# Two-layer hybrid transformer block: attention, gated convolution, gated feed-forward, adaptive normalisation

A Trainium2 kernel in Tile, and a series of changes to it. Each change is traced through the code, then its result is given.

The kernel keeps 512 tokens in four fp32 tiles `H` and runs two layers, each of a feed-forward, a mixer (two attention groups and a convolution) and a second feed-forward. `load_unit` brings each weight block of the feed-forwards and mixers through a two-slot `stg` tile into a `ring` tile of tag `w`, which holds a high F32R half and the remainder; the matmuls add three partial products per contraction block in PSUM. The gates and all modulation columns but `COLS[0]` and `COLS[1]`, which `pre_first` computes from `w_ada0`, are computed from `w_ada` in steps that `ffn` slips between its own instructions. `U` (`UH`, `UL`) carries the normalised, transposed activations into each `ffn` and `mixer`, and in the mixer it later carries the attention and convolution outputs. Order comes from tracked accesses to each tile and from the slots of each tag, which tiles take in the order of their first writes.

## The inputs

The reference program's inputs, by name, type and shape:

~~~text
x: float32 [1, 256, 1024]
c: float32 [1, 1024]
ctx: float32 [1, 256, 1024]
c_ctx: float32 [1024]
w_ada: float32 [2, 1024, 9216]
b_ada: float32 [2, 9216]
norm_g: float32 [2, 6, 1024]
w_in: float32 [2, 1024, 2560]
qk_g: float32 [2, 2, 64]
rpb: float32 [2, 6, 15, 31]
conv_w: float32 [2, 3, 256]
w_o: float32 [2, 1024, 1024]
ffn_wi: float32 [2, 2, 1024, 5632]
ffn_wo: float32 [2, 2, 2816, 1024]
~~~

## The kernel

This version passes the check below.

~~~python
from contextlib import ExitStack, contextmanager
import concourse.bass as bass
import concourse.tile as tile
from concourse import mybir
from concourse._compat import with_exitstack
F32 = mybir.dt.float32
F32R = mybir.dt.float32r
BF16 = mybir.dt.bfloat16
AF = mybir.ActivationFunctionType
ALU = mybir.AluOpType
AX = mybir.AxisListType
PSUM = bass.MemoryType.PSUM
DRAM = bass.MemoryType.DRAM
D = 1024
NF = 22
FGROUPS = [(0, 4), (4, 4), (8, 4), (12, 4), (16, 4), (20, 2)]
EPS = 1e-6
NEG = -1e30
@with_exitstack
def tile_hybrid_block(ctx: ExitStack, tc: tile.TileContext, xin, c2, w_ada, w_ada0, bcol, grow, gcol, win, qkg, bias_in,
                      convw, woa, wi, wo, ident, rope, out):
    nc = tc.nc
    pe, act, dve, pool, sp = nc.tensor, nc.scalar, nc.vector, nc.gpsimd, nc.sync
    const = ctx.enter_context(tc.tile_pool(name="const", bufs=1))
    stg = ctx.enter_context(tc.tile_pool(name="stg", bufs=2))
    ring = ctx.enter_context(tc.tile_pool(name="ring", bufs=8))
    upool = ctx.enter_context(tc.tile_pool(name="upool", bufs=1))
    work = ctx.enter_context(tc.tile_pool(name="work", bufs=1))
    small = ctx.enter_context(tc.tile_pool(name="small", bufs=4))
    ps_tr = ctx.enter_context(tc.tile_pool(name="ps_tr", bufs=2, space=PSUM))
    dpool = ctx.enter_context(tc.tile_pool(name="dpool", bufs=2, space=DRAM))
    I = const.tile([128, 128], F32, name="I")
    H = [const.tile([128, D], F32, name=f"H{t}") for t in range(4)]
    C2 = const.tile([128, 8, 2], F32, name="C2")
    S = const.tile([128, 8, 32], F32, name="S")
    GC = const.tile([128, 12, 8], F32, name="GC")
    ROPE = const.tile([128, 2, 2, 64], F32, name="ROPE")
    CW = const.tile([128, 2, 3, 2], F32, name="CW")
    NHALF = const.tile([128, 8], F32, name="NHALF")
    COLS = [const.tile([128, 8, 2], F32, name=f"COLS{m}") for m in range(18)]
    BC = const.tile([128, 18, 8], F32, name="BC")
    ONES = const.tile([128, 32], F32, name="ONES")
    GP = [const.tile([128, 8, 2], F32, name=f"GP{j}") for j in range(6)]
    sp.dma_start(out=C2, in_=c2)
    sp.dma_start(out=I, in_=ident)
    pool.dma_start(out=GC, in_=gcol)
    pool.dma_start(out=BC, in_=bcol)
    pool.dma_start(out=ROPE, in_=rope)
    pool.dma_start(out=CW, in_=convw)
    dve.memset(S, 0.0)
    dve.memset(NHALF, -0.5)
    dve.memset(ONES, 1.0)
    act.activation(S[:, :, 0:2], C2, AF.Silu)
    cur = {}
    @contextmanager
    def phase(name, mm_bufs, at_bufs=0, pv_bufs=0):
        with tc.tile_pool(name=name, bufs=1, reuse_waits="tile") as ph:
            with tc.tile_pool(name=name + "_ps", bufs=1, space=PSUM, reuse_waits="tile") as pp:
                cur["mm"] = lambda: pp.tile([128, 512], F32, name="mm", tag="mm", bufs=mm_bufs)
                cur["at"] = lambda: pp.tile([128, 512], F32, name="at", tag="at", bufs=at_bufs)
                cur["pv"] = lambda: pp.tile([128, 512], F32, name="pv", tag="pv", bufs=pv_bufs)
                yield ph
    def mm(out, lhsT, rhs, first, last):
        pe.matmul(out, lhsT=lhsT, rhs=rhs, start=first, stop=last)
    def load_unit(src):
        s = stg.tile([128, 1024], F32, name="stg", tag="stg")
        sp.dma_start(out=s, in_=src)
        w = ring.tile([128, 2, 1024], F32R, name="w", tag="w")
        act.copy(w[:, 0], s)
        dve.tensor_tensor(out=w[:, 1], in0=s, in1=w[:, 0].bitcast(F32), op=ALU.subtract)
        return w
    def rstd(ss, n, w=1):
        m = small.tile([128, w], F32, name="rm", tag=f"rm{w}")
        dve.tensor_scalar(out=m, in0=ss, scalar1=1.0 / n, scalar2=EPS, op0=ALU.mult, op1=ALU.add)
        r = small.tile([128, w], F32, name="rr", tag=f"rr{w}")
        pool.tensor_tensor(out=r, in0=m, in1=NHALF[:, 0:w], op=ALU.pow)
        return r
    gates = {}
    def set_cols(m, k0, nk, src):
        l, mi = divmod(m, 9)
        dve.tensor_tensor(out=COLS[m][:, k0:k0 + nk], in0=src,
                          in1=BC[:, m, k0:k0 + nk].unsqueeze(2).to_broadcast([128, nk, 2]), op=ALU.add)
        if mi % 3 == 1:
            gi = 6 * l + 2 * (mi // 3)
            dve.scalar_tensor_tensor(
                out=GP[3 * l + mi // 3][:, k0:k0 + nk], in0=COLS[m][:, k0:k0 + nk], scalar=1.0,
                in1=GC[:, gi, k0:k0 + nk].unsqueeze(2).to_broadcast([128, nk, 2]), op0=ALU.add, op1=ALU.mult)
    def ada_quarter(ph, qd):
        pb = cur["mm"]()
        p = pb[:, 0:128]
        for kp in range(4):
            s = ph.tile([128, 2, 2, 256], F32, name="adas", tag="adas", bufs=8)
            sp.dma_start(out=s.rearrange("p a b c -> p (a b c)"), in_=w_ada0[qd, kp])
            for k2 in range(2):
                kt = 2 * kp + k2
                for j in range(4):
                    mm(p[32 * j:32 * j + 32], S[:, kt], s[:, k2, j // 2, 128 * (j % 2):128 * (j % 2) + 128],
                       kt == 0, kt == 7)
        R = work.tile([128, 2, 512], F32, name="grow", tag="grow")[:, 0]
        act.copy(R[:, 0:128], p)
        pt = ps_tr.tile([128, 4, 128], F32, name="ptr", tag="ptr")
        pe.transpose(pt[:, 0], R[:, 0:128], I)
        pv = pt[:, 0].rearrange("p (m q r) -> p m q r", m=2, q=2)
        for m in range(2):
            set_cols(m, 2 * qd, 2, pv[:, m, :, 0:2])
    ada_acc = {}
    def ada_step(ph, m, kt):
        l, mi = divmod(m, 9)
        s = ph.tile([128, 1024], F32, name="adas", tag="adas", bufs=2)
        sp.dma_start(out=s, in_=w_ada[l, 128 * kt:128 * kt + 128, 1024 * mi:1024 * mi + 1024])
        if kt == 0:
            ada_acc[m] = ph.tile([128, 2, 1024], F32, name="acc", tag="acc")
        acc = ada_acc[m]
        for v in range(2):
            if m == 17 and v == 1:
                continue
            if kt == 0:
                dve.tensor_scalar(out=acc[:, v], in0=s, scalar1=S[:, kt, v:v + 1], scalar2=None, op0=ALU.mult)
            else:
                dve.scalar_tensor_tensor(out=acc[:, v], in0=s, scalar=S[:, kt, v:v + 1], in1=acc[:, v],
                                         op0=ALU.mult, op1=ALU.add)
    def ada_finish(ph, m):
        l, mi = divmod(m, 9)
        acc = ada_acc.pop(m)
        gate = mi % 3 == 2
        rows = work.tile([128, 2, 512], F32, name="grow", tag="grow")
        R = rows[:, 0]
        if gate:
            sp.dma_start(out=rows, in_=grow[3 * l + mi // 3])
        p = ps_tr.tile([128, 4, 128], F32, name="ptr", tag="ptr")
        pf = p.rearrange("p a b -> p (a b)")
        for j in range(4):
            hf, v = divmod(j, 2)
            mm(pf[32 * j:32 * j + 32], ONES, acc[:, 0 if m == 17 else v, 512 * hf:512 * hf + 512], True, True)
        if gate:
            dve.tensor_tensor(out=R, in0=pf, in1=R, op=ALU.add)
            dve.scalar_tensor_tensor(out=R, in0=R, scalar=1.0 if mi == 5 else 0.5, in1=rows[:, 1],
                                     op0=ALU.mult, op1=ALU.mult)
            dr = dpool.tile([4, 512], F32, name="dr", tag="dr")
            pool.dma_start(out=dr, in_=R.rearrange("(j r) c -> j r c", r=32)[:, 0])
            gates[m] = dr
        else:
            act.copy(R, pf)
            pt = ps_tr.tile([128, 4, 128], F32, name="ptr", tag="ptr")
            for b in range(4):
                pe.transpose(pt[:, b], R[:, 128 * b:128 * b + 128], I)
            pv = pt.rearrange("p b (h v r) -> p h b v r", h=2, v=2)
            for hf in range(2):
                set_cols(m, 4 * hf, 4, pv[:, hf, :, :, 0])
    ada_todo = []
    for m in range(2, 18):
        for kt in range(8):
            ada_todo.append((lambda ph, m=m, kt=kt: ada_step(ph, m, kt)))
        ada_todo.append((lambda ph, m=m: ada_finish(ph, m)))
    ada_done = [0]
    def ada_to(ph, n):
        while ada_done[0] < min(n, len(ada_todo)):
            ada_todo[ada_done[0]](ph)
            ada_done[0] += 1
    def load_gate(l, mi, nv):
        G = work.tile([128, 2, 1024], F32, name="G", tag="G")
        dr = gates.pop(9 * l + mi)
        for v in range(nv):
            pool.dma_start(out=G[:, v].rearrange("p (h c) -> p h c", h=2),
                           in_=bass.AP(tensor=dr.tensor, offset=dr.offset + 512 * v, ap=[[0, 128], [1024, 2], [1, 512]]))
        return G
    def sumsq(src, n):
        j = work.tile([128, 1024], BF16, name="junk", tag="junk")
        ss = small.tile([128, 1], F32, name="ss", tag="ss", bufs=12)
        act.activation(j[:, 0:n], src, AF.Square, accum_out=ss)
        return ss
    UH = upool.tile([128, 8, 512], F32R, name="Uh")
    UL = upool.tile([128, 8, 512], F32R, name="Ul")
    def new_u():
        return UH, UL
    def normed_t(t):
        r = rstd(sumsq(H[t], D), D)
        xn = work.tile([128, 1024], F32, name="xn", tag="xn")
        act.activation(xn, H[t], AF.Copy, scale=r)
        for hb in range(2):
            pt = ps_tr.tile([128, 4, 128], F32, name="ptr", tag="ptr")
            for b in range(4):
                k = 4 * hb + b
                pe.transpose(pt[:, b], xn[:, 128 * k:128 * k + 128], I)
            yield hb, pt
    def pre(t, l, j, U):
        v = 0 if t < 2 else 1
        gs = COLS[9 * l + 3 * j]
        gp = GP[3 * l + j]
        uf = work.tile([128, 8, 128], F32, name="uf", tag="uf")
        c = slice(128 * t, 128 * t + 128)
        for hb, pt in normed_t(t):
            for b in range(4):
                k = 4 * hb + b
                g, sh = gp[:, k, v:v + 1], gs[:, k, v:v + 1]
                if hb == 0:
                    act.activation(uf[:, k], pt[:, b], AF.Identity, scale=g, bias=sh)
                else:
                    dve.tensor_scalar(out=uf[:, k], in0=pt[:, b], scalar1=g, scalar2=sh, op0=ALU.mult, op1=ALU.add)
            ks = slice(4 * hb, 4 * hb + 4)
            act.copy(U[0][:, ks, c], uf[:, ks])
            dve.tensor_tensor(out=U[1][:, ks, c], in0=uf[:, ks], in1=U[0][:, ks, c].bitcast(F32), op=ALU.subtract)
    def pre_first(ph):
        U = new_u()
        XT = ph.tile([128, 8, 512], F32, name="XT", tag="XT")
        for t in (2, 3, 0, 1):
            for hb, pt in normed_t(t):
                act.copy(XT[:, 4 * hb:4 * hb + 4, 128 * t:128 * t + 128], pt)
        for qd in range(4):
            ada_quarter(ph, qd)
            uf = work.tile([128, 8, 128], F32, name="uf", tag="uf")
            uv = uf.rearrange("p (k c) t -> p k (c t)", k=2)
            ks = slice(2 * qd, 2 * qd + 2)
            for k2 in range(2):
                k = 2 * qd + k2
                for v in range(2):
                    c = slice(256 * v, 256 * v + 256)
                    dve.tensor_scalar(out=uv[:, k2, c], in0=XT[:, k, c], scalar1=GP[0][:, k, v:v + 1],
                                      scalar2=COLS[0][:, k, v:v + 1], op0=ALU.mult, op1=ALU.add)
            act.copy(U[0][:, ks], uv)
            dve.tensor_tensor(out=U[1][:, ks], in0=uv, in1=U[0][:, ks].bitcast(F32), op=ALU.subtract)
        return U
    def post(t, yg, ss0, ss1):
        ss = small.tile([128, 1], F32, name="sst", tag="sst")
        dve.tensor_tensor(out=ss, in0=ss0, in1=ss1, op=ALU.add)
        r = rstd(ss, D)
        w = D // len(yg)
        for i, y in enumerate(yg):
            h = H[t][:, w * i:w * i + w]
            dve.scalar_tensor_tensor(out=h, in0=y, scalar=r, in1=h, op0=ALU.mult, op1=ALU.add)
    def ffn(ph, l, i, U, tiles, after, ada_target, mode):
        mi = 2 if i == 0 else 8
        lo_c, n_c = 128 * min(tiles), 128 * len(tiles)
        ys, sss, acts = {}, {}, {}
        ada0 = ada_done[0]
        def load_up(fs):
            return {(f, u): load_unit(wi[l, i, f, u]) for f in fs for u in range(2)}
        def up(fs, ws, segs, c0, n):
            pss = {(f, u): cur["mm"]() for f in fs for u in range(2)}
            for k0, nk, s0, sn in segs:
                for f in fs:
                    for u in range(2):
                        w = ws[f, u]
                        po = pss[f, u][:, s0 - c0:s0 - c0 + sn]
                        for kt in range(k0, k0 + nk):
                            wh = w[:, 0, 128 * kt:128 * kt + 128]
                            wl = w[:, 1, 128 * kt:128 * kt + 128]
                            mm(po, wh, U[0][:, kt, s0:s0 + sn], kt == 0, False)
                            mm(po, wh, U[1][:, kt, s0:s0 + sn], False, False)
                            mm(po, wl, U[0][:, kt, s0:s0 + sn], False, kt == 7)
            for f in fs:
                sg = ph.tile([128, 512], F32, name="sg", tag="sg")
                act.activation(sg[:, 0:n], pss[f, 0][:, 0:n], AF.Silu)
                dve.tensor_tensor(out=sg[:, 0:n], in0=pss[f, 1][:, 0:n], in1=sg[:, 0:n], op=ALU.mult)
                if f not in acts:
                    acts[f] = ph.tile([128, 2, 512], F32R, name="a", tag="a", bufs=6)
                a = acts[f]
                c = slice(c0 - lo_c, c0 - lo_c + n)
                act.copy(a[:, 0, c], sg[:, 0:n])
                ins = dve.tensor_tensor(out=a[:, 1, c], in0=sg[:, 0:n], in1=a[:, 0, c].bitcast(F32), op=ALU.subtract)
                if c0 == lo_c and 3 <= f < 20:
                    with tc.issue_after(ins.ins):
                        ada_to(ph, ada0 + (ada_target - ada0) * (f - 2) // 17)
        def up_all(fs, mode=""):
            if mode == "k":
                segs = [(2 * qd, 2, lo_c, n_c) for qd in range(4)]
            elif mode == "tok":
                segs = [(0, 8, 256, 256), (0, 8, 0, 256)]
            else:
                segs = [(0, 8, lo_c, n_c)]
            up(fs, load_up(fs), segs, lo_c, n_c)
        def load_down(f0, nf, hf):
            return [load_unit(wo[l, i, (f0 + fp) // 2, hf]) for fp in range(0, nf, 2)]
        def down(f0, nf, wu, parts, first, last):
            for part in parts:
                ps = {x: cur["mm"]() for x in part}
                for f in range(nf):
                    for t, hf in part:
                        if hf not in wu:
                            wu[hf] = load_down(f0, nf, hf)
                        p = ps[t, hf]
                        c = 128 * t - lo_c
                        ah, al = acts[f0 + f][:, 0, c:c + 128], acts[f0 + f][:, 1, c:c + 128]
                        wh = wu[hf][f // 2][:, 0, 512 * (f % 2):512 * (f % 2) + 512]
                        wl = wu[hf][f // 2][:, 1, 512 * (f % 2):512 * (f % 2) + 512]
                        mm(p, ah, wh, f == 0, False)
                        mm(p, al, wh, False, False)
                        mm(p, ah, wl, False, f == nf - 1)
                for t, hf in part:
                    p = ps[t, hf]
                    if t not in ys:
                        ys[t] = ph.tile([128, 1024], F32, name="y", tag="y", bufs=4)
                    y = ys[t][:, 512 * hf:512 * hf + 512]
                    if first:
                        act.copy(y, p)
                    else:
                        dve.tensor_tensor(out=y, in0=p, in1=y, op=ALU.add)
                    if last:
                        sss[t, hf] = sumsq(y, 512)
                        dve.tensor_tensor(out=y, in0=y, in1=G[0][:, 0 if t < 2 else 1, 512 * hf:512 * hf + 512], op=ALU.mult)
                        if hf == 1:
                            post(t, [ys[t]], sss[t, 0], sss[t, 1])
                            after(t)
        G = []
        up_all([0, 1, 2], mode)
        up_all([3])
        for g, (f0, nf) in enumerate(FGROUPS[:-1]):
            f1 = f0 + nf
            if f1 < 20:
                up_all([f1, f1 + 1])
            elif len(tiles) == 4:
                wup = load_up([20, 21])
                up([20, 21], wup, [(0, 8, 256, 256)], 256, 256)
            else:
                up_all([20, 21])
            down(f0, nf, {}, [[(t, hf)] for hf in range(2) for t in tiles], g == 0, False)
            if f1 < 20:
                up_all([f1 + 2, f1 + 3])
        G.append(load_gate(l, mi, 1 if len(tiles) == 2 else 2))
        wu = {}
        if len(tiles) == 4:
            down(20, 2, wu, [[(2, 0), (2, 1)], [(3, 0), (3, 1)]], False, True)
            up([20, 21], wup, [(0, 8, 0, 256)], 0, 256)
            down(20, 2, wu, [[(t, hf) for t in (0, 1) for hf in range(2)]], False, True)
        else:
            down(20, 2, wu, [[(0, 0), (0, 1)], [(1, 0), (1, 1)]], False, True)
    def mixer(ph, l, U, after):
        full = l == 0
        order = (2, 3, 0, 1)
        GT = ph.tile([128, 8, 64], F32, name="GT", tag="GT")
        for h0, nh, row in ((0, 6, 2 * l), (6, 2, 2 * l + 1)):
            sp.dma_start(out=GT[:, h0:h0 + nh],
                         in_=bass.AP(tensor=qkg.tensor, offset=qkg.offset + 64 * row, ap=[[0, 128], [0, nh], [1, 64]]))
        dve.tensor_scalar(out=GT[:, 0:6], in0=GT[:, 0:6], scalar1=0.125, scalar2=None, op0=ALU.mult)
        V = ph.tile([128, 4, 512], F32, name="V", tag="V")
        QK = ph.tile([128, 4, 512], F32, name="QK", tag="QK")
        KB = ph.tile([128, 3, 512], F32, name="KB", tag="KB")
        QB = ph.tile([128, 3, 512], F32, name="QB", tag="QB")
        def tm_block(u0, t, ws, c0=0):
            p = cur["mm"]()
            c = slice(128 * t, 128 * t + 128)
            for kt in range(8):
                uh, ul = U[0][:, kt, c], U[1][:, kt, c]
                o = 512 * (kt % 2)
                wh = ws[kt // 2][:, 0, o + c0:o + 512]
                wl = ws[kt // 2][:, 1, o + c0:o + 512]
                mm(p[:, c0:512], uh, wh, kt == 0, False)
                mm(p[:, c0:512], ul, wh, False, False)
                mm(p[:, c0:512], uh, wl, False, kt == 7)
            return p
        wv = [load_unit(win[l, j]) for j in range(4)]
        wqk = [load_unit(win[l, 4 + j]) for j in range(4)]
        def token_block(t):
            p = tm_block(0, t, wv)
            act.copy(V[:, t], p)
            h0 = 0 if (full or t < 2) else 6
            nh = 8 - h0
            p = tm_block(4, t, wqk, 64 * h0)
            pv = p.rearrange("p (h d) -> p h d", d=64)[:, h0:8]
            sq = ph.tile([128, 8, 64], F32, name="sq", tag="t2", bufs=4)
            act.activation(sq[:, h0:8], pv, AF.Square)
            ss = small.tile([128, 8], F32, name="ss8", tag="ss8")
            dve.tensor_reduce(out=ss[:, 0:nh], in_=sq[:, h0:8], op=ALU.add, axis=AX.X)
            r = rstd(ss[:, 0:nh], 64, nh)
            qn = ph.tile([128, 8, 64], F32, name="qn", tag="t2", bufs=4)
            dve.tensor_tensor(out=qn[:, h0:8], in0=pv, in1=r.unsqueeze(2).to_broadcast([128, nh, 64]), op=ALU.mult)
            dve.tensor_tensor(out=qn[:, h0:8], in0=qn[:, h0:8], in1=GT[:, h0:8], op=ALU.mult)
            if t < 2:
                m1 = ph.tile([128, 8, 64], F32, name="m1", tag="t2", bufs=4)
                dve.tensor_tensor(out=m1, in0=qn, in1=ROPE[:, t, 0:1].to_broadcast([128, 8, 64]), op=ALU.mult)
                m2 = sq
                qv = qn.rearrange("p h (a s f) -> p (h a) s f", a=2, s=2)
                mv = m2.rearrange("p h (a s f) -> p (h a) s f", a=2, s=2)
                sv = ROPE[:, t, 1].rearrange("p (a s f) -> p a s f", a=2, s=2)
                for s in range(2):
                    dve.tensor_tensor(
                        out=mv[:, :, s].rearrange("p (h a) f -> p h a f", a=2),
                        in0=qv[:, :, 1 - s].rearrange("p (h a) f -> p h a f", a=2),
                        in1=sv[:, :, s].unsqueeze(1).to_broadcast([128, 8, 2, 16]), op=ALU.mult)
                dve.tensor_tensor(out=qn, in0=m1, in1=m2, op=ALU.add)
            pt = ps_tr.tile([128, 4, 128], F32, name="ptr", tag="ptr")
            j0 = h0 // 2
            for j in range(j0, 4):
                pe.transpose(pt[:, j], qn[:, 2 * j:2 * j + 2].rearrange("p h d -> p (h d)"), I)
            act.copy(QK[:, j0:4, 128 * t:128 * t + 128], pt[:, j0:4])
        def fm_tile(idx, c0, n):
            w = load_unit(win[l, idx])
            p = cur["mm"]()
            for kt in range(8):
                wh = w[:, 0, 128 * kt:128 * kt + 128]
                wl = w[:, 1, 128 * kt:128 * kt + 128]
                mm(p[:, 0:n], wh, U[0][:, kt, c0:c0 + n], kt == 0, False)
                mm(p[:, 0:n], wh, U[1][:, kt, c0:c0 + n], False, False)
                mm(p[:, 0:n], wl, U[0][:, kt, c0:c0 + n], False, kt == 7)
            return p
        nq = 512 if full else 256
        oa = work.tile([128, 2, 512], F32, name="uf", tag="uf")
        ob = ph.tile([128, 512], F32, name="ob", tag="ob")
        oc = work.tile([128, 2, 512], F32, name="xn", tag="xn")
        od = work.tile([128, 4, 256], F32, name="grow", tag="grow")
        b0 = 256 if full else 0
        O = []
        def of(mk, c):
            if mk < 2:
                return oa[:, mk, c]
            if mk == 2:
                return ob[:, c]
            if mk < 6:
                return od[:, mk - 3, c.start - b0:c.stop - b0]
            return oc[:, mk - 6, c]
        def split_o(dst, src):
            act.copy(O[0][dst], src)
            dve.tensor_tensor(out=O[1][dst], in0=src, in1=O[0][dst].bitcast(F32), op=ALU.subtract)
        def fm_b():
            for j in range(3):
                p = fm_tile(8 + j, 0, 512)
                act.copy(KB[:, j], p)
                p = fm_tile(11 + j, 0, nq)
                act.activation(QB[:, j, 0:nq], p[:, 0:nq], AF.Copy, scale=0.125)
        def fm_conv():
            for ct in range(2):
                px = fm_tile(14 + 3 * ct, 0, nq)
                cx = ph.tile([128, 512], F32, name="cx", tag="t2", bufs=4)
                act.copy(cx[:, 0:nq], px[:, 0:nq])
                pc = fm_tile(15 + 3 * ct, 0, nq)
                ns = nq // 256
                z = ph.tile([128, 2, 258], F32, name="z", tag="z")
                dve.memset(z, 0.0)
                dve.tensor_tensor(out=z[:, 0:ns, 1:257], in0=pc[:, 0:nq].rearrange("p (s t) -> p s t", t=256),
                                  in1=cx[:, 0:nq].rearrange("p (s t) -> p s t", t=256), op=ALU.mult)
                o = oc[:, ct]
                ov = o[:, 0:nq].rearrange("p (s t) -> p s t", t=256)
                dve.tensor_scalar(out=ov, in0=z[:, 0:ns, 0:256], scalar1=CW[:, l, 0, ct:ct + 1], scalar2=None,
                                  op0=ALU.mult)
                dve.scalar_tensor_tensor(out=ov, in0=z[:, 0:ns, 1:257], scalar=CW[:, l, 1, ct:ct + 1], in1=ov,
                                         op0=ALU.mult, op1=ALU.add)
                dve.scalar_tensor_tensor(out=ov, in0=z[:, 0:ns, 2:258], scalar=CW[:, l, 2, ct:ct + 1], in1=ov,
                                         op0=ALU.mult, op1=ALU.add)
                pb = fm_tile(16 + 3 * ct, 0, nq)
                dve.tensor_tensor(out=o[:, 0:nq], in0=pb[:, 0:nq], in1=o[:, 0:nq], op=ALU.mult)
        def unit(q, k, k0, nk, bias):
            p = cur["at"]()
            ps = p[:, 0:nk]
            mm(ps, q, k, True, True)
            nmx = small.tile([128, 1], F32, name="nmx", tag="nmx")
            P = ph.tile([128, 512], F32, name="P", tag="P", bufs=3)
            if bias is None:
                dve.tensor_reduce(out=nmx, in_=ps, op=ALU.max, axis=AX.X, negate=True)
                src = ps
            else:
                dve.tensor_tensor_reduce(out=P[:, 0:nk], in0=ps, in1=bias, op0=ALU.add, op1=ALU.max, scale=1.0,
                                         scalar=NEG, accum_out=nmx)
                dve.tensor_scalar(out=nmx, in0=nmx, scalar1=-1.0, scalar2=None, op0=ALU.mult)
                src = P[:, 0:nk]
            sm = small.tile([128, 1], F32, name="sm", tag="sm")
            act.activation(P[:, 0:nk], src, AF.Exp, bias=nmx, accum_out=sm)
            rs = small.tile([128, 1], F32, name="rs", tag="rs")
            dve.reciprocal(rs, sm)
            dve.tensor_scalar(out=P[:, 0:nk], in0=P[:, 0:nk], scalar1=rs, scalar2=None, op0=ALU.mult)
            pt = ps_tr.tile([128, 4, 128], F32, name="ptr", tag="ptr")
            nb = nk // 128
            for b in range(nb):
                pe.transpose(pt[:, b], P[:, 128 * b:128 * b + 128], I)
            PT = ph.tile([128, 4, 128], F32, name="PT", tag="PT", bufs=3)
            act.copy(PT[:, 0:nb], pt[:, 0:nb])
            return PT
        def pair(A, j, qt):
            lat = qt < 2
            k0, nk = (0, 512) if lat else (256, 256)
            pts = []
            for b in range(2):
                r = slice(64 * b, 64 * b + 64)
                qs = slice(128 * qt, 128 * qt + 128)
                if A:
                    pts.append(unit(QK[r, j, qs], QK[r, 3, k0:k0 + nk], k0, nk, None))
                else:
                    bias = None
                    if lat:
                        h = 2 * j + b
                        bias = ph.tile([128, 512], F32, name="bias", tag="bias", bufs=2)
                        pool.memset(bias[:, 256:512], 0.0)
                        pool.dma_start(out=bias[:, 0:256], in_=bias_in[l, h, qt])
                    pts.append(unit(QB[r, j, qs], KB[r, j, k0:k0 + nk], k0, nk, bias))
            pb = cur["pv"]()
            po = pb[:, 0:128]
            for kb in range(nk // 128):
                t = k0 // 128 + kb
                for b in range(2):
                    vc = 64 * b if A else 128 + 64 * (2 * j + b)
                    mm(po[64 * b:64 * b + 64], V[:, t, vc:vc + 64], pts[b][:, kb], kb == 0, kb == nk // 128 - 1)
            mk = j if A else 3 + j
            qs = slice(128 * qt, 128 * qt + 128)
            if O:
                split_o((slice(None), mk, qs), po)
            else:
                act.copy(of(mk, qs), po)
        def attend(A, qts):
            for j in range(3):
                for qt in qts:
                    pair(A, j, qt)
        def convert(c0, mks):
            c = slice(c0, c0 + 256)
            for mk in mks:
                split_o((slice(None), mk, c), of(mk, c))
        for t in (2, 3):
            token_block(t)
        if full:
            attend(True, (2, 3))
        for t in (0, 1):
            token_block(t)
        fm_b()
        attend(True, (0, 1))
        if full:
            attend(False, (2, 3))
            fm_conv()
            O.extend(new_u())
            convert(256, range(8))
            attend(False, (0, 1))
            convert(0, (0, 1, 2, 6, 7))
        else:
            attend(False, (0, 1))
            fm_conv()
            O.extend(new_u())
            convert(0, range(8))
        G = load_gate(l, 5, 2 if full else 1)
        wo_u = [[load_unit(woa[l, hf, kp]) for kp in range(4)] for hf in range(2)]
        for t in (order if full else (0, 1)):
            yg, sss = [], []
            for hf in range(2):
                p = cur["mm"]()
                c = slice(128 * t, 128 * t + 128)
                for k in range(8):
                    o = 512 * (k % 2)
                    w = wo_u[hf][k // 2]
                    wh, wl = w[:, 0, o:o + 512], w[:, 1, o:o + 512]
                    mm(p, O[0][:, k, c], wh, k == 0, False)
                    mm(p, O[1][:, k, c], wh, False, False)
                    mm(p, O[0][:, k, c], wl, False, k == 7)
                sss.append(sumsq(p, 512))
                y = ph.tile([128, 512], F32, name="yg", tag="t2", bufs=4)
                dve.tensor_tensor(out=y, in0=p, in1=G[:, 0 if t < 2 else 1, 512 * hf:512 * hf + 512], op=ALU.mult)
                yg.append(y)
            post(t, yg, *sss)
            after(t)
    def chain(l, j):
        box = []
        def after(t):
            if not box:
                box.append(new_u())
            pre(t, l, j, box[0])
        return box, after
    for t in (2, 3, 0, 1):
        sp.dma_start(out=H[t], in_=xin[128 * t:128 * t + 128])
    with phase("st", 6) as ph:
        U = pre_first(ph)
    order = (2, 3, 0, 1)
    box, after = chain(0, 1)
    with phase("ffn", 6) as ph:
        ffn(ph, 0, 0, U, order, after, 54, "k")
    box2, after = chain(0, 2)
    with phase("mix", 3, 2, 1) as ph:
        mixer(ph, 0, box[0], after)
    box, after = chain(1, 0)
    with phase("ffn", 6) as ph:
        ffn(ph, 0, 1, box2[0], order, after, 90, "tok")
    box2, after = chain(1, 1)
    with phase("ffn", 6) as ph:
        ffn(ph, 1, 0, box[0], order, after, 144, "tok")
    box, after = chain(1, 2)
    with phase("mix", 3, 2, 1) as ph:
        mixer(ph, 1, box2[0], after)
    def store(t):
        sp.dma_start(out=out[128 * t:128 * t + 128], in_=H[t])
    with phase("ffn", 6) as ph:
        ffn(ph, 1, 1, box[0], (0, 1), store, 144, "")
def kernel(**inputs):
    import numpy as np
    import concourse.bacc as bacc
    from concourse.bass_utils import run_bass_kernel_spmd
    a = {k: np.asarray(v) for k, v in inputs.items()}
    f32 = np.float32
    arrays = {}
    arrays["xin"] = np.concatenate([a["x"][0], a["ctx"][0]], axis=0)
    arrays["c2"] = np.stack([a["c"][0], a["c_ctx"]], axis=-1).reshape(8, 128, 2).transpose(1, 0, 2)
    arrays["w_ada"] = a["w_ada"]
    first = a["w_ada"][0, :, 0:2048].reshape(4, 2, 128, 2, 4, 256)
    arrays["w_ada0"] = first.transpose(4, 0, 2, 1, 3, 5).reshape(4, 4, 128, 1024)
    arrays["bcol"] = a["b_ada"].reshape(18, 8, 128).transpose(2, 0, 1)
    grow = np.zeros((6, 2, 2, 32, 2, 512), f32)
    for l in range(2):
        for i in range(3):
            m = 1024 * (3 * i + 2)
            grow[3 * l + i, :, :, 0, 0] = a["b_ada"][l, m:m + 1024].reshape(2, 1, 512)
            grow[3 * l + i, :, :, 0, 1] = a["norm_g"][l, 2 * i + 1].reshape(2, 1, 512)
    arrays["grow"] = grow.reshape(6, 128, 2, 512)
    arrays["gcol"] = a["norm_g"].reshape(12, 8, 128).transpose(2, 0, 1)
    w_in = a["w_in"]
    r = np.arange
    heads = [0, 3, 1, 4, 2, 5]
    cols_qk = np.concatenate([r(64 * h, 64 * h + 64) for h in heads] + [r(768, 896)])
    cols_v = np.concatenate([r(896, 1024), r(1408, 1792)])
    win = np.empty((2, 20, 128, 1024), f32)
    for l in range(2):
        for u0, cols in ((0, cols_v), (4, cols_qk)):
            win[l, u0:u0 + 4] = w_in[l][:, cols].reshape(4, 2, 128, 512).transpose(0, 2, 1, 3).reshape(4, 128, 1024)
        starts = [1024, 1152, 1280, 384, 512, 640, 1792, 2304, 2048, 1920, 2432, 2176]
        for j, c0 in enumerate(starts):
            win[l, 8 + j] = w_in[l][:, c0:c0 + 128].reshape(8, 128, 128).transpose(1, 0, 2).reshape(128, 1024)
    arrays["win"] = win
    arrays["qkg"] = a["qk_g"].reshape(4, 64)
    q = np.arange(256)
    qr, qc, kr, kc = q[:, None] // 64, q[:, None] % 64, q[None] // 64, q[None] % 64
    cs = np.clip(qc - 8, 0, 48)
    inside = (kc >= cs) & (kc < cs + 16)
    bias = a["rpb"][:, :, kr - qr + 7, np.clip(kc - qc + 15, 0, 30)]
    arrays["bias"] = np.where(inside, bias, f32(NEG)).reshape(2, 6, 2, 128, 256)
    arrays["convw"] = a["conv_w"].reshape(2, 3, 2, 128).transpose(3, 0, 1, 2)
    rows_o = np.concatenate([r(64 * h, 64 * h + 64) for h in heads] + [r(384, 1024)])
    woa = a["w_o"][:, rows_o].reshape(2, 4, 2, 128, 2, 512).transpose(0, 4, 1, 3, 2, 5)
    arrays["woa"] = woa.reshape(2, 2, 4, 128, 1024)
    wi = a["ffn_wi"].reshape(2, 2, 8, 128, 2, 22, 128).transpose(0, 1, 5, 4, 3, 2, 6)
    arrays["wi"] = wi.reshape(2, 2, 22, 2, 128, 1024)
    wo = a["ffn_wo"].reshape(2, 2, 11, 2, 128, 2, 512).transpose(0, 1, 2, 5, 4, 3, 6)
    arrays["wo"] = wo.reshape(2, 2, 11, 2, 128, 1024)
    arrays["ident"] = np.eye(128, dtype=f32)
    pos = np.arange(256)
    freq = (f32(1.0) / (f32(10000.0) ** (np.arange(16, dtype=f32) / f32(16)))).astype(f32)
    ang = np.stack([(pos // 64).astype(f32)[:, None] * freq, (pos % 64).astype(f32)[:, None] * freq], axis=1)
    cos, sin = np.cos(ang).astype(f32), np.sin(ang).astype(f32)
    tab = np.empty((256, 2, 2, 2, 16), f32)
    tab[:, 0] = cos[:, :, None, :]
    tab[:, 1, :, 0] = -sin
    tab[:, 1, :, 1] = sin
    arrays["rope"] = tab.reshape(2, 128, 2, 64).transpose(1, 0, 2, 3)
    arrays = {k: np.ascontiguousarray(v) for k, v in arrays.items()}
    nc = bacc.Bacc("TRN2", target_bir_lowering=False, num_devices=1)
    names = ["xin", "c2", "w_ada", "w_ada0", "bcol", "grow", "gcol", "win", "qkg", "bias", "convw", "woa", "wi", "wo", "ident", "rope"]
    feed, args = {}, []
    for n in names:
        v = arrays[n]
        feed[f"in_{n}_dram"] = v
        args.append(nc.dram_tensor(f"in_{n}_dram", v.shape, mybir.dt.from_np(v.dtype), kind="ExternalInput").ap())
    args.append(nc.dram_tensor("out_0_dram", (256, 1024), F32, kind="ExternalOutput").ap())
    with tile.TileContext(nc, schedule_with_timeline_sim=True) as tc:
        tile_hybrid_block(tc, *args)
    res = run_bass_kernel_spmd(nc, [feed], core_ids=[0])
    return res.results[0]["out_0_dram"].reshape(1, 256, 1024)
~~~

## The check

Each version is built for the chip and then run in the instruction-level simulator with its race detector on. The run must end, and the outputs must be finite and agree with the reference within bounds. A version can fail by a data race (a PSUM bank conflict among them), a semaphore race, a deadlock, NaN or inf, wrong values, a read of memory that it has not written, or a refusal by the build. The simulator fills memory that was never written with NaN and refuses most reads of bytes that still belong to an earlier tile. Tile gives a tile its slot at its first write; tiles of one tag take their slots in the order in which the code first writes them, while other ready work may be reordered; a deadlock over slots is found when the kernel is built.

## Change 1, to the kernel above

This one passes the check and is taken as given; some later changes start from it.

~~~diff
--- before.py
+++ after.py
@@ -62,6 +62,8 @@
                 yield ph
     def mm(out, lhsT, rhs, first, last):
         pe.matmul(out, lhsT=lhsT, rhs=rhs, start=first, stop=last)
+    def next_slot():
+        return ring.tile([128, 2, 1024], F32R, name="w", tag="w")
     def load_unit(src):
         s = stg.tile([128, 1024], F32, name="stg", tag="stg")
         sp.dma_start(out=s, in_=src)
~~~

## Change 2, on top of change 1

~~~diff
--- before.py
+++ after.py
@@ -23,7 +23,7 @@
     pe, act, dve, pool, sp = nc.tensor, nc.scalar, nc.vector, nc.gpsimd, nc.sync
     const = ctx.enter_context(tc.tile_pool(name="const", bufs=1))
     stg = ctx.enter_context(tc.tile_pool(name="stg", bufs=2))
-    ring = ctx.enter_context(tc.tile_pool(name="ring", bufs=8))
+    ring = ctx.enter_context(tc.tile_pool(name="ring", bufs=1))
     upool = ctx.enter_context(tc.tile_pool(name="upool", bufs=1))
     work = ctx.enter_context(tc.tile_pool(name="work", bufs=1))
     small = ctx.enter_context(tc.tile_pool(name="small", bufs=4))
@@ -67,7 +67,7 @@
     def load_unit(src):
         s = stg.tile([128, 1024], F32, name="stg", tag="stg")
         sp.dma_start(out=s, in_=src)
-        w = ring.tile([128, 2, 1024], F32R, name="w", tag="w")
+        w = next_slot()
         act.copy(w[:, 0], s)
         dve.tensor_tensor(out=w[:, 1], in0=s, in1=w[:, 0].bitcast(F32), op=ALU.subtract)
         return w
@@ -335,9 +335,11 @@
                          in_=bass.AP(tensor=qkg.tensor, offset=qkg.offset + 64 * row, ap=[[0, 128], [0, nh], [1, 64]]))
         dve.tensor_scalar(out=GT[:, 0:6], in0=GT[:, 0:6], scalar1=0.125, scalar2=None, op0=ALU.mult)
         V = ph.tile([128, 4, 512], F32, name="V", tag="V")
-        QK = ph.tile([128, 4, 512], F32, name="QK", tag="QK")
-        KB = ph.tile([128, 3, 512], F32, name="KB", tag="KB")
-        QB = ph.tile([128, 3, 512], F32, name="QB", tag="QB")
+        nq = 512 if full else 256
+        AQ = ph.tile([128, 3, 2, nq], F32R, name="AQ", tag="AQ")
+        AK = ph.tile([128, 2, 512], F32R, name="AK", tag="AK")
+        AL = ph.tile([128, 512], F32R, name="AL", tag="AL")
+        R = [slice(0, 64), slice(64, 128)]
         def tm_block(u0, t, ws, c0=0):
             p = cur["mm"]()
             c = slice(128 * t, 128 * t + 128)
@@ -352,6 +354,7 @@
             return p
         wv = [load_unit(win[l, j]) for j in range(4)]
         wqk = [load_unit(win[l, 4 + j]) for j in range(4)]
+        BQ, BK, BL = [], [], []
         def token_block(t):
             p = tm_block(0, t, wv)
             act.copy(V[:, t], p)
@@ -384,7 +387,15 @@
             j0 = h0 // 2
             for j in range(j0, 4):
                 pe.transpose(pt[:, j], qn[:, 2 * j:2 * j + 2].rearrange("p h d -> p (h d)"), I)
-            act.copy(QK[:, j0:4, 128 * t:128 * t + 128], pt[:, j0:4])
+            c = slice(128 * t, 128 * t + 128)
+            for b in range(2):
+                if j0 == 0:
+                    act.copy(AQ[R[b], :, b, c], pt[R[b], 0:3])
+                    dve.tensor_tensor(out=AQ[R[1 - b], :, b, c], in0=pt[R[b], 0:3],
+                                      in1=AQ[R[b], :, b, c].bitcast(F32), op=ALU.subtract)
+                act.copy(AK[R[b], b, c], pt[R[b], 3])
+                dve.tensor_copy(AK[R[1 - b], b, c], AK[R[b], b, c])
+                dve.tensor_tensor(out=AL[R[b], c], in0=pt[R[b], 3], in1=AK[R[b], b, c].bitcast(F32), op=ALU.subtract)
         def fm_tile(idx, c0, n):
             w = load_unit(win[l, idx])
             p = cur["mm"]()
@@ -395,7 +406,6 @@
                 mm(p[:, 0:n], wh, U[1][:, kt, c0:c0 + n], False, False)
                 mm(p[:, 0:n], wl, U[0][:, kt, c0:c0 + n], False, kt == 7)
             return p
-        nq = 512 if full else 256
         oa = work.tile([128, 2, 512], F32, name="uf", tag="uf")
         ob = ph.tile([128, 512], F32, name="ob", tag="ob")
         oc = work.tile([128, 2, 512], F32, name="xn", tag="xn")
@@ -414,11 +424,25 @@
             act.copy(O[0][dst], src)
             dve.tensor_tensor(out=O[1][dst], in0=src, in1=O[0][dst].bitcast(F32), op=ALU.subtract)
         def fm_b():
+            bl = []
             for j in range(3):
+                while len(bl) < 5 * j + 5:
+                    w = next_slot().rearrange("p a (b c) -> p (a b) c", c=512)
+                    bl.extend(w[:, x] for x in range(4))
+                b5 = bl[5 * j:5 * j + 5]
+                BK.append(b5[0:2])
+                BL.append(b5[2])
+                BQ.append(b5[3:5])
                 p = fm_tile(8 + j, 0, 512)
-                act.copy(KB[:, j], p)
+                for b in range(2):
+                    act.copy(BK[j][b][R[b]], p[R[b]])
+                    dve.tensor_copy(BK[j][b][R[1 - b]], BK[j][b][R[b]])
+                    dve.tensor_tensor(out=BL[j][R[b]], in0=p[R[b]], in1=BK[j][b][R[b]].bitcast(F32), op=ALU.subtract)
                 p = fm_tile(11 + j, 0, nq)
-                act.activation(QB[:, j, 0:nq], p[:, 0:nq], AF.Copy, scale=0.125)
+                for b in range(2):
+                    act.activation(BQ[j][b][R[b], 0:nq], p[R[b], 0:nq], AF.Copy, scale=0.125)
+                    dve.scalar_tensor_tensor(out=BQ[j][b][R[1 - b], 0:nq], in0=p[R[b], 0:nq], scalar=0.125,
+                                             in1=BQ[j][b][R[b], 0:nq].bitcast(F32), op0=ALU.mult, op1=ALU.subtract)
         def fm_conv():
             for ct in range(2):
                 px = fm_tile(14 + 3 * ct, 0, nq)
@@ -440,10 +464,11 @@
                                          op0=ALU.mult, op1=ALU.add)
                 pb = fm_tile(16 + 3 * ct, 0, nq)
                 dve.tensor_tensor(out=o[:, 0:nq], in0=pb[:, 0:nq], in1=o[:, 0:nq], op=ALU.mult)
-        def unit(q, k, k0, nk, bias):
+        def unit(q, k, kl, b, nk, bias):
             p = cur["at"]()
             ps = p[:, 0:nk]
-            mm(ps, q, k, True, True)
+            mm(ps, q, k, True, False)
+            mm(ps, q[R[b]], kl[R[b]], False, True)
             nmx = small.tile([128, 1], F32, name="nmx", tag="nmx")
             P = ph.tile([128, 512], F32, name="P", tag="P", bufs=3)
             if bias is None:
@@ -471,10 +496,10 @@
             k0, nk = (0, 512) if lat else (256, 256)
             pts = []
             for b in range(2):
-                r = slice(64 * b, 64 * b + 64)
                 qs = slice(128 * qt, 128 * qt + 128)
+                ks = slice(k0, k0 + nk)
                 if A:
-                    pts.append(unit(QK[r, j, qs], QK[r, 3, k0:k0 + nk], k0, nk, None))
+                    pts.append(unit(AQ[:, j, b, qs], AK[:, b, ks], AL[:, ks], b, nk, None))
                 else:
                     bias = None
                     if lat:
@@ -482,7 +507,7 @@
                         bias = ph.tile([128, 512], F32, name="bias", tag="bias", bufs=2)
                         pool.memset(bias[:, 256:512], 0.0)
                         pool.dma_start(out=bias[:, 0:256], in_=bias_in[l, h, qt])
-                    pts.append(unit(QB[r, j, qs], KB[r, j, k0:k0 + nk], k0, nk, bias))
+                    pts.append(unit(BQ[j][b][:, qs], BK[j][b][:, ks], BL[j][:, ks], b, nk, bias))
             pb = cur["pv"]()
             po = pb[:, 0:128]
             for kb in range(nk // 128):
~~~

The change splits attention queries and keys into high and low F32R parts, keeps group B's parts in `ring` tiles from `next_slot`, and sets `ring` to `bufs=1`. Two things are to be checked: whether the two matmuls in `unit` sum the intended partial products over written rows, and whether the tiles of tag `w` alive together fit the slots of `ring`.

`AQ[:, j, b, qs]` holds the high query in rows `R[b]` and its remainder in rows `R[1 - b]`; `AK[:, b, ks]` holds the high key in both halves, and `fm_b` lays out `BQ` and `BK` alike. The first matmul sums two products over 128 written rows, the second adds high query times `AL` or `BL` over 64. The scores are as intended.

In the first `ffn`, `wup = load_up([20, 21])` asks for four tiles of tag `w`, and `ring` has one slot. Unit (20, 0) takes it and keeps it for its last reader, `up([20, 21], wup, [(0, 8, 0, 256)], 0, 256)`. The `mm` tiles of that call are first written after `pss[20, 1]` of the earlier `up` on `wup`, whose matmuls read unit (20, 1). Unit (20, 1) waits for the slot of (20, 0), so the circle closes.

The two `stg` slots then hold the data of (20, 1) and (21, 0), and (21, 1) cannot load. This call's `G` is never read out, so the mixer's `G` waits as well. `wv` and `wqk` also outgrow one slot, but come later in tag order.

Verdict: it deadlocks.

Result: the version deadlocked.

~~~text
DeadlockException: Deadlock detected!
Tile G_5099 (needed by I-5100, InstDMACopy from kernel.py::166) is waiting for a slot of tag 'G' (without tag= or offset=, a tile's tag is its name) of pool 'work' (bufs=1); all of that tag's slots are held by G_2846.
Tile w_2589 (needed by I-2590, InstTensorCopy from kernel.py::71) is waiting for a slot of tag 'w' (without tag= or offset=, a tile's tag is its name) of pool 'ring' (bufs=1); all of that tag's slots are held by w_2584.
Tile stg_2597 (needed by I-2598, InstDMACopy from kernel.py::69) is waiting for a slot of tag 'stg' (without tag= or offset=, a tile's tag is its name) of pool 'stg' (bufs=2); all of that tag's slots are held by stg_2587, stg_2592.
If the tiles on a line above must be live at the same time, raise bufs= for their tag or give some of them another tag.
[cut]
~~~

## Change 3, on top of change 1

~~~diff
--- before.py
+++ after.py
@@ -67,7 +67,7 @@
     def load_unit(src):
         s = stg.tile([128, 1024], F32, name="stg", tag="stg")
         sp.dma_start(out=s, in_=src)
-        w = ring.tile([128, 2, 1024], F32R, name="w", tag="w")
+        w = next_slot()
         act.copy(w[:, 0], s)
         dve.tensor_tensor(out=w[:, 1], in0=s, in1=w[:, 0].bitcast(F32), op=ALU.subtract)
         return w
@@ -335,9 +335,11 @@
                          in_=bass.AP(tensor=qkg.tensor, offset=qkg.offset + 64 * row, ap=[[0, 128], [0, nh], [1, 64]]))
         dve.tensor_scalar(out=GT[:, 0:6], in0=GT[:, 0:6], scalar1=0.125, scalar2=None, op0=ALU.mult)
         V = ph.tile([128, 4, 512], F32, name="V", tag="V")
-        QK = ph.tile([128, 4, 512], F32, name="QK", tag="QK")
-        KB = ph.tile([128, 3, 512], F32, name="KB", tag="KB")
-        QB = ph.tile([128, 3, 512], F32, name="QB", tag="QB")
+        nq = 512 if full else 256
+        AQ = ph.tile([128, 3, 2, nq], F32R, name="AQ", tag="AQ")
+        AK = ph.tile([128, 2, 512], F32R, name="AK", tag="AK")
+        AL = ph.tile([128, 512], F32R, name="AL", tag="AL")
+        R = [slice(0, 64), slice(64, 128)]
         def tm_block(u0, t, ws, c0=0):
             p = cur["mm"]()
             c = slice(128 * t, 128 * t + 128)
@@ -352,6 +354,7 @@
             return p
         wv = [load_unit(win[l, j]) for j in range(4)]
         wqk = [load_unit(win[l, 4 + j]) for j in range(4)]
+        BQ, BK, BL = [], [], []
         def token_block(t):
             p = tm_block(0, t, wv)
             act.copy(V[:, t], p)
@@ -384,7 +387,15 @@
             j0 = h0 // 2
             for j in range(j0, 4):
                 pe.transpose(pt[:, j], qn[:, 2 * j:2 * j + 2].rearrange("p h d -> p (h d)"), I)
-            act.copy(QK[:, j0:4, 128 * t:128 * t + 128], pt[:, j0:4])
+            c = slice(128 * t, 128 * t + 128)
+            for b in range(2):
+                if j0 == 0:
+                    act.copy(AQ[R[b], :, b, c], pt[R[b], 0:3])
+                    dve.tensor_tensor(out=AQ[R[1 - b], :, b, c], in0=pt[R[b], 0:3],
+                                      in1=AQ[R[b], :, b, c].bitcast(F32), op=ALU.subtract)
+                act.copy(AK[R[b], b, c], pt[R[b], 3])
+                dve.tensor_copy(AK[R[1 - b], b, c], AK[R[b], b, c])
+                dve.tensor_tensor(out=AL[R[b], c], in0=pt[R[b], 3], in1=AK[R[b], b, c].bitcast(F32), op=ALU.subtract)
         def fm_tile(idx, c0, n):
             w = load_unit(win[l, idx])
             p = cur["mm"]()
@@ -395,7 +406,6 @@
                 mm(p[:, 0:n], wh, U[1][:, kt, c0:c0 + n], False, False)
                 mm(p[:, 0:n], wl, U[0][:, kt, c0:c0 + n], False, kt == 7)
             return p
-        nq = 512 if full else 256
         oa = work.tile([128, 2, 512], F32, name="uf", tag="uf")
         ob = ph.tile([128, 512], F32, name="ob", tag="ob")
         oc = work.tile([128, 2, 512], F32, name="xn", tag="xn")
@@ -414,11 +424,25 @@
             act.copy(O[0][dst], src)
             dve.tensor_tensor(out=O[1][dst], in0=src, in1=O[0][dst].bitcast(F32), op=ALU.subtract)
         def fm_b():
+            bl = []
             for j in range(3):
+                while len(bl) < 5 * j + 5:
+                    w = next_slot().rearrange("p a (b c) -> p (a b) c", c=512)
+                    bl.extend(w[:, x] for x in range(4))
+                b5 = bl[5 * j:5 * j + 5]
+                BK.append(b5[0:2])
+                BL.append(b5[2])
+                BQ.append(b5[3:5])
                 p = fm_tile(8 + j, 0, 512)
-                act.copy(KB[:, j], p)
+                for b in range(2):
+                    act.copy(BK[j][b][R[b]], p[R[b]])
+                    dve.tensor_copy(BK[j][b][R[1 - b]], BK[j][b][R[b]])
+                    dve.tensor_tensor(out=BL[j][R[b]], in0=p[R[b]], in1=BK[j][b][R[b]].bitcast(F32), op=ALU.subtract)
                 p = fm_tile(11 + j, 0, nq)
-                act.activation(QB[:, j, 0:nq], p[:, 0:nq], AF.Copy, scale=0.125)
+                for b in range(2):
+                    act.activation(BQ[j][b][R[b], 0:nq], p[R[b], 0:nq], AF.Copy, scale=0.125)
+                    dve.scalar_tensor_tensor(out=BQ[j][b][R[1 - b], 0:nq], in0=p[R[b], 0:nq], scalar=0.125,
+                                             in1=BQ[j][b][R[b], 0:nq].bitcast(F32), op0=ALU.mult, op1=ALU.subtract)
         def fm_conv():
             for ct in range(2):
                 px = fm_tile(14 + 3 * ct, 0, nq)
@@ -440,10 +464,11 @@
                                          op0=ALU.mult, op1=ALU.add)
                 pb = fm_tile(16 + 3 * ct, 0, nq)
                 dve.tensor_tensor(out=o[:, 0:nq], in0=pb[:, 0:nq], in1=o[:, 0:nq], op=ALU.mult)
-        def unit(q, k, k0, nk, bias):
+        def unit(q, k, kl, b, nk, bias):
             p = cur["at"]()
             ps = p[:, 0:nk]
-            mm(ps, q, k, True, True)
+            mm(ps, q, k, True, False)
+            mm(ps, q[R[b]], kl[R[b]], False, True)
             nmx = small.tile([128, 1], F32, name="nmx", tag="nmx")
             P = ph.tile([128, 512], F32, name="P", tag="P", bufs=3)
             if bias is None:
@@ -471,10 +496,10 @@
             k0, nk = (0, 512) if lat else (256, 256)
             pts = []
             for b in range(2):
-                r = slice(64 * b, 64 * b + 64)
                 qs = slice(128 * qt, 128 * qt + 128)
+                ks = slice(k0, k0 + nk)
                 if A:
-                    pts.append(unit(QK[r, j, qs], QK[r, 3, k0:k0 + nk], k0, nk, None))
+                    pts.append(unit(AQ[:, j, b, qs], AK[:, b, ks], AL[:, ks], b, nk, None))
                 else:
                     bias = None
                     if lat:
@@ -482,7 +507,7 @@
                         bias = ph.tile([128, 512], F32, name="bias", tag="bias", bufs=2)
                         pool.memset(bias[:, 256:512], 0.0)
                         pool.dma_start(out=bias[:, 0:256], in_=bias_in[l, h, qt])
-                    pts.append(unit(QB[r, j, qs], KB[r, j, k0:k0 + nk], k0, nk, bias))
+                    pts.append(unit(BQ[j][b][:, qs], BK[j][b][:, ks], BL[j][:, ks], b, nk, bias))
             pb = cur["pv"]()
             po = pb[:, 0:128]
             for kb in range(nk // 128):
~~~

The change splits attention queries and keys into high and low F32R parts, keeping group B's parts in tiles that `fm_b` takes from `ring` through `next_slot`. Two things are to be checked: whether `ring` always has a slot for the next `load_unit` while `fm_b`'s tiles are live, and whether `AQ`, `AK` and `AL` hold matching parts in each half for `unit`.

`wv` and `wqk` fill the eight slots of tag `w`; their last readers are the matmuls of `token_block(t)` at t = 1, which need no further `w` tile, so all eight come free. In `fm_b` the `while` line takes 2, 1 and 1 tiles to reach 5, 10 and 15 blocks at four blocks a tile. These four tiles live until `attend(False, (0, 1))`. Four slots remain for `fm_tile`, whose unit feeds one chain of 24 matmuls and is then released. The eight `wo_u` units follow in the code, and no score waits for them, so a slot always comes.

With `j0 == 0`, rows `R[b]` of `AQ` get the high query and rows `R[1 - b]` its remainder. `AK[:, b]` gets the high key in both halves, `AL[R[b], c]` the key's remainder. The 128-row matmul yields high·high plus low·high, and the 64-row one adds high·low. In layer 1, tokens with t ≥ 2 have `j0` = 3 and skip `AQ`, which is 256 wide there and read only for `qt` 0 and 1. Every row read is written and matched.

Verdict: it passes the check.

Result: the version passed the check.

## Change 4, on top of change 3

~~~diff
--- before.py
+++ after.py
@@ -23,7 +23,7 @@
     pe, act, dve, pool, sp = nc.tensor, nc.scalar, nc.vector, nc.gpsimd, nc.sync
     const = ctx.enter_context(tc.tile_pool(name="const", bufs=1))
     stg = ctx.enter_context(tc.tile_pool(name="stg", bufs=2))
-    ring = ctx.enter_context(tc.tile_pool(name="ring", bufs=8))
+    ring = ctx.enter_context(tc.tile_pool(name="ring", bufs=1))
     upool = ctx.enter_context(tc.tile_pool(name="upool", bufs=1))
     work = ctx.enter_context(tc.tile_pool(name="work", bufs=1))
     small = ctx.enter_context(tc.tile_pool(name="small", bufs=4))
@@ -62,8 +62,12 @@
                 yield ph
     def mm(out, lhsT, rhs, first, last):
         pe.matmul(out, lhsT=lhsT, rhs=rhs, start=first, stop=last)
+    RING = [ring.tile([128, 2, 1024], F32R, name=f"W{i}") for i in range(8)]
+    slots = list(range(8))
     def next_slot():
-        return ring.tile([128, 2, 1024], F32R, name="w", tag="w")
+        i = slots.pop(0)
+        slots.append(i)
+        return RING[i]
     def load_unit(src):
         s = stg.tile([128, 1024], F32, name="stg", tag="stg")
         sp.dma_start(out=s, in_=src)
@@ -354,7 +358,11 @@
             return p
         wv = [load_unit(win[l, j]) for j in range(4)]
         wqk = [load_unit(win[l, 4 + j]) for j in range(4)]
-        BQ, BK, BL = [], [], []
+        held = [slots.pop() for _ in range(4)][::-1]
+        bl = [RING[i].rearrange("p a (b c) -> p (a b) c", c=512)[:, x] for i in held for x in range(4)]
+        BQ = [bl[2 * j:2 * j + 2] for j in range(3)]
+        BK = [bl[6 + 2 * j:8 + 2 * j] for j in range(3)]
+        BL = bl[12:15]
         def token_block(t):
             p = tm_block(0, t, wv)
             act.copy(V[:, t], p)
@@ -467,7 +475,7 @@
         def unit(q, k, kl, b, nk, bias):
             p = cur["at"]()
             ps = p[:, 0:nk]
-            mm(ps, q, k, True, False)
+            mm(ps, q[R[b]], k[R[b]], True, False)
             mm(ps, q[R[b]], kl[R[b]], False, True)
             nmx = small.tile([128, 1], F32, name="nmx", tag="nmx")
             P = ph.tile([128, 512], F32, name="P", tag="P", bufs=3)
@@ -549,6 +557,7 @@
             fm_conv()
             O.extend(new_u())
             convert(0, range(8))
+        slots.extend(held)
         G = load_gate(l, 5, 2 if full else 1)
         wo_u = [[load_unit(woa[l, hf, kp]) for kp in range(4)] for hf in range(2)]
         for t in (order if full else (0, 1)):
~~~

The change uses eight fixed `RING` tiles, reserves four in `held` for group B's operands, and restricts the first matmul in `unit` to rows `R[b]`. Two things are to be checked: whether scores summed over rows `R[b]` alone keep the output within bounds, and whether `fm_b`, with its `next_slot` calls and appends, still fills the blocks that `pair` reads.

With both matmuls in `unit` on rows `R[b]`, 64 rows give high query times high key and 64 give high query times the key's remainder. Only the query remainder's product is lost, and every row read is written.

`BQ`, `BK` and `BL` start with three entries each, on blocks 0–5, 6–11 and 12–14 of the 16 in `held`. The appends in `fm_b` land at indices 3 to 5, while its writes and the reads in `pair` both use `j` 0 to 2, so the blocks read are filled. The extra `next_slot` calls merely rotate the other four tiles.

The fault is in `ffn`. `next_slot` returns the same tile every eighth call without regard to readers still to come. `wup = load_up([20, 21])` makes four calls, the `down` for `f0` = 16 makes four, and the first `down(20, 2, wu, ...)` makes two, which return the tiles of `wup` (20, 0) and (20, 1). They receive `wo` data before `up([20, 21], wup, [(0, 8, 0, 256)], 0, 256)` reads them as `wi`. Program order is respected, so no race appears. Both halves of hidden block 20 are wrong for tokens 0 to 255 in all three four-tile `ffn` calls, and `store` writes out those tokens.

Verdict: it gives wrong values.

Result: the version gave wrong values.

~~~text
output 0 (1, 256, 1024): relative error 1.329e-01 (under 2e-2 is asked for); farthest at (0, 188, 543): 2.2804415225982666 for -0.24579918384552002
~~~
